# A change to a kernel

A Trainium2 kernel in raw Bass. Each change is traced through the code before it is run; then its result is given, and at the end why.

## The inputs

From the reference program:

~~~python
D_MODEL = 1024
BATCH = 1
SEQ = 256
DEPTH = 1
DEC_BATCH = 8
DEC_SEQ = 4
PAST_LEN = 2048
PAGE_SIZE = 128
POOL_WINDOWS = (2, 4, 8, 16)
POOL_GROUPS = 4
POOL_GROUP_DIM = D_MODEL // 8
D_POOL = POOL_GROUPS * POOL_GROUP_DIM
POOL_BUF = 16 - 1
RET_HEADS = 4
RET_DK = D_MODEL // 8
RET_DV = D_MODEL // 4
D_RET_K = RET_HEADS * RET_DK
D_RET_V = RET_HEADS * RET_DV
RET_CHUNK = 128
ROPE_BASE = 10000.0
IN_WIDTHS = (D_POOL, D_RET_K, D_RET_K, D_RET_V, D_RET_V, D_MODEL, D_MODEL)
D_IN = D_POOL + 2 * D_RET_K + 2 * D_RET_V + 2 * D_MODEL
N_EXPERTS = 64
TOP_K = 8
N_GROUPS = 8
TOPK_GROUPS = 4
D_EXPERT = D_MODEL // 4
ROUTED_SCALE = 2.5
N_MOD = 6
EPS = 1e-6
kernel_name = "hybrid_pool_retention_moe_decode_step"
_drawn_inputs = setup_inputs
def setup_inputs(seed: int = 0) -> dict:
    key = jax.random.key(seed)
    ks = jax.random.split(key, 32)
    nrm = jax.random.normal
    f32 = jnp.float32
    inp = {
        "x_prompt": nrm(ks[0], (BATCH, SEQ, D_MODEL), f32),
        "x_sample": nrm(ks[1], (DEC_BATCH, DEC_SEQ, D_MODEL), f32),
        "c_prompt": nrm(ks[2], (BATCH, D_MODEL), f32),
        "c_sample": nrm(ks[3], (DEC_BATCH, D_MODEL), f32),
        "state_pool": nrm(ks[4], (DEPTH, DEC_BATCH, POOL_BUF, D_POOL), f32),
        "state_ret": 0.5 * nrm(ks[5], (DEPTH, DEC_BATCH, RET_HEADS, RET_DK, RET_DV), f32),
        "w_ada": 0.5 * D_MODEL ** -0.5 * nrm(ks[6], (DEPTH, D_MODEL, N_MOD * D_MODEL), f32),
        "b_ada": 0.01 * nrm(ks[7], (DEPTH, N_MOD * D_MODEL), f32),
        "g_norm1": 1.0 + 0.01 * nrm(ks[8], (DEPTH, D_MODEL), f32),
        "w_in": D_MODEL ** -0.5 * nrm(ks[9], (DEPTH, D_MODEL, D_IN), f32),
        "w_pool_group": POOL_GROUP_DIM ** -0.5 * nrm(ks[10], (DEPTH, POOL_GROUPS, POOL_GROUP_DIM, POOL_GROUP_DIM), f32),
        "pool_scale": 1.0 + 0.1 * nrm(ks[11], (DEPTH, D_POOL), f32),
        "w_branch_pool": D_POOL ** -0.5 * nrm(ks[12], (DEPTH, D_POOL, D_MODEL), f32),
        "w_branch_ret": D_RET_V ** -0.5 * nrm(ks[13], (DEPTH, D_RET_V, D_MODEL), f32),
        "w_out": D_MODEL ** -0.5 * nrm(ks[14], (DEPTH, D_MODEL, D_MODEL), f32),
        "g_norm2": 1.0 + 0.01 * nrm(ks[15], (DEPTH, D_MODEL), f32),
        "w_router": D_MODEL ** -0.5 * nrm(ks[16], (DEPTH, D_MODEL, N_EXPERTS), f32),
        "b_router": 0.01 * nrm(ks[17], (DEPTH, N_EXPERTS), f32),
        "w_exp_gate": D_MODEL ** -0.5 * nrm(ks[18], (DEPTH, N_EXPERTS, D_MODEL, D_EXPERT), f32),
        "w_exp_up": D_MODEL ** -0.5 * nrm(ks[19], (DEPTH, N_EXPERTS, D_MODEL, D_EXPERT), f32),
        "w_exp_down": D_EXPERT ** -0.5 * nrm(ks[20], (DEPTH, N_EXPERTS, D_EXPERT, D_MODEL), f32),
        "w_sh_gate": D_MODEL ** -0.5 * nrm(ks[21], (DEPTH, D_MODEL, D_EXPERT), f32),
        "w_sh_up": D_MODEL ** -0.5 * nrm(ks[22], (DEPTH, D_MODEL, D_EXPERT), f32),
        "w_sh_down": D_EXPERT ** -0.5 * nrm(ks[23], (DEPTH, D_EXPERT, D_MODEL), f32),
        "g_final": 1.0 + 0.01 * nrm(ks[24], (D_MODEL,), f32),
    }
    return inp
def setup_inputs(seed=0):
    import zlib
    import numpy as np
    out = dict(_drawn_inputs(seed))
    spreads = {}
    factors = {}
    for name, (base, spread) in spreads.items():
        noise = np.random.default_rng([zlib.crc32(name.encode()), seed]).standard_normal(out[name].shape)
        drawn = base * np.exp(spread * noise) if base else spread * noise
        out[name] = __import__('jax').numpy.asarray(drawn.astype(out[name].dtype))
    for name, factor in factors.items():
        out[name] = (out[name] * factor).astype(out[name].dtype)
    return out
~~~

## The kernel

This version passes the check below. Parts that the changes do not touch are left out, as marked.

~~~python
import itertools
from contextlib import ExitStack
import numpy as np
import concourse.bass as bass
from concourse import mybir
ALU = mybir.AluOpType
ACT = mybir.ActivationFunctionType
F32 = mybir.dt.float32
F32R = mybir.dt.float32r
I32 = mybir.dt.int32
AX_X = mybir.AxisListType.X
P = 128
D = 1024
KD = D // P
SEQ, DEC_B, DEC_L = 256, 8, 4
NS = DEC_B * DEC_L
T = SEQ + NS
# ... lines 18 to 21 left out
G = 4
DV = 256
# ... lines 24 to 30 left out
DE = 256
SCALE_OUT = 2.5
EPS = 1e-6
BC = 512
RING = 3
# ... lines 36 to 74 left out
Z_U, Z_Q, Z_K, Z_G, Z_A, Z_B = 0, 4, 8, 12, 20, 28
NZ = 36
# ... lines 77 to 143 left out
def bcast(ap, at, n):
    wide = ap.unsqueeze(at)
    shape = list(wide.shape)
    shape[at] = n
    return wide.broadcast_to(shape)
def build(nc, consts, x_prompt, x_sample, c_prompt, c_sample, state_pool, state_ret, w_ada, b_ada, g_norm1,
          w_in, w_pool_group, pool_scale, w_branch_pool, w_branch_ret, w_out, g_norm2, w_router, b_router,
          w_exp_gate, w_exp_up, w_exp_down, w_sh_gate, w_sh_up, w_sh_down, g_final,
# ... lines 152 to 155 left out
    with ExitStack() as ctx:
        def sb(name, shape):
            return ctx.enter_context(nc.sbuf_tensor(name, shape, F32))
        def sb_r(name, shape):
            return ctx.enter_context(nc.sbuf_tensor(name, shape, F32R))
        def sem(name):
            return ctx.enter_context(nc.semaphore(name))
# ... lines 163 to 173 left out
        mixer = ExitStack()
        def mb(name, shape):
            return mixer.enter_context(nc.sbuf_tensor(name, shape, F32))
        ring = mb("ring", [P, RING, KD * BC])
        split = ExitStack()
        t_hi, t_lo = ([split.enter_context(nc.sbuf_tensor(f"t_{name}{j}", [P, KD, P], F32R)) for j in range(4)]
                      for name in ("hi", "lo"))
        x_hi = split.enter_context(nc.sbuf_tensor("x_hi", [P, KD, T], F32R))
        x_lo = split.enter_context(nc.sbuf_tensor("x_lo", [P, KD, T], F32R))
        split.close()
        S = mb("S", [P, G, DEC_B, DV])
        scratch = mb("scratch", [P, 5100])
        v = mb("v", [P, 3, D])
        zT = mb("zT", [P, NZ, T])
        SP0 = mb("SP0", [P, G, DV])
        ktok = mb("ktok", [P, 2, G * P])
        qd = mb("qd", [P, G, CHUNK + NS])
        sT = mb("sT", [P, 2, T])
# ... lines 192 to 197 stand in the diff
            w_gu[j] = sb(f"w_gu{j}", [P, 2, KD, DE])
        for j in (2, 3):
            w_dn[j] = sb(f"w_dn{j}", [P, 2, D])
# ... lines 201 to 203 left out
        shared = ExitStack()
        sh_gu = shared.enter_context(nc.sbuf_tensor("sh_gu", [P, 2, KD, DE], F32))
        sh_dn = shared.enter_context(nc.sbuf_tensor("sh_dn", [P, 2, D], F32))
        shared.close()
# ... lines 208 to 224 left out
        ids = ctx.enter_context(nc.sbuf_tensor("ids", [1, NCH], I32))
        nquads = ctx.enter_context(nc.sbuf_tensor("nquads", [1, 2], I32))
        routing = ExitStack()
        def rb(name, shape):
            return routing.enter_context(nc.sbuf_tensor(name, shape, F32))
# ... lines 230 to 238 left out
        routing.close()
# ... lines 240 to 256 left out
        prow = sT[:, :, :].rearrange("p u t -> p (u t)")[0:DEC_B * PB, 0:G * P]
        LP, LS = SEQ + PB, DEC_L + PB
        PW = LP + DEC_B * LS
# ... lines 260 to 262 left out
        arow_b = hflat[:, 1792:1792 + BC]
# ... lines 264 to 266 left out
        QW = DEC_B * (NS + DEC_L)
        qblk = scratch[:, 2304:2304 + G * QW].rearrange("p (h c) -> p h c", h=G)
        kblk = scratch[:, 3456:3456 + 2 * G * P].rearrange("p (j n) -> p j n", j=2)
        otok = scratch[:, 4480:4480 + DV]
        seq_hot = (zT[0:NSEQ, 8, 0:SEQ], zT[0:NSEQ, 9, 0:NS])
# ... lines 272 to 345 left out
        x_hn = ring_of_six(G)
        x_a, x_ss = [], []
# ... lines 348 to 350 left out
        x_r = ring_of_six(KD)
        x_m = ring_of_six(KD)
# ... lines 353 to 426 left out
        before = list(M.count)
# ... lines 428 to 447 left out
        def m_fill_wait(pe, f, q=None):
            if f[1] > 0:
                pe.wait_ge(mfree[f[0]], later(f, q))
        def m_read_wait(eng, f, q=None):
            eng.wait_ge(mready[f[0]], later((f[0], f[1] + 1), q))
# ... lines 453 to 455 left out
        ring_in = [sem(f"ring_in{i}") for i in range(RING)]
        first_in = [sem(f"first_in{c}") for c in range(2)]
        br_in = [sem(f"br_in{h}") for h in range(2)]
        stored = sem("stored")
        S_ = {}
# ... lines 461 to 467 stand in the diff
        N_ADA_A, N_UQK, N_V, N_FM, N_ADA_B = 4, 3, 2, 6, 8
        n_v = N_ADA_A
        n_uqk = n_v + N_V
# ... lines 471 to 474 left out
        n_br = [n_mix + 7, n_mix + 10]
        n_wo = [n_mix + 11, n_mix + 12]
        x_last = {n_bp: x_a[-1], n_br[0]: x_r[3], n_br[1]: x_r[7], n_wo[0]: x_m[3], n_wo[1]: x_m[7],
# ... lines 478 to 481 left out
        TILES_PER_TURN = 4 * RING
        def raw_tile(t):
            return wblk(N_ADA_A + t // 4)[:, :, t % 4 * P:(t % 4 + 1) * P]
        def slot(n):
            return n % RING
        def wblk(n):
            return ring[:, slot(n), :].rearrange("p (k c) -> p k c", k=KD)
        def arrived(pe, n, more=0):
            if n == n_v:
# ... lines 491 to 496 stand in the diff
            return wada.rearrange("(k p) c -> p k c", p=P)[:, 2 * j:2 * j + 2, bass.ds(AC * g, AC)]
        def cols(w, c0):
            return w.rearrange("(k p) c -> p k c", p=P)[:, :, bass.ds(c0, BC)]
# ... lines 500 to 502 left out
        shared_in = [sem(f"shared_in{j}") for j in range(2)]
# ... lines 504 to 523 left out
        def table(at_, n):
            return ctab[:, at_ - C_TIE:at_ - C_TIE + n]
        N_FRONT_STORES = 1 + 2 + 1 + G
        block = ctx.enter_context(nc.Block())
# ... lines 528 to 531 left out
        def _(sp):
# ... lines 533 to 540 left out
            def used(n):
# ... lines 542 to 547 left out
                if N_ADA_A <= n < n_mix:
                    sp.wait_ge(S_["tile_lo"], 4 * (n - N_ADA_A + 1))
            def stream(n, src):
                if n >= RING:
                    used(n - RING)
                sp.dma_start(slabs(n) if n < N_ADA_A or n in n_ada else wblk(n), src)\
                  .then_inc(ring_in[slot(n)], 16)
            def load_gate_up(dst, wg, wu, arrive):
                sp.dma_start(dst[:, 0, :, :], wg).then_inc(arrive, 16)
                sp.dma_start(dst[:, 1, :, :], wu).then_inc(arrive, 16)
# ... lines 558 to 563 left out
            used(n_v - RING)
            for c in range(2):
                cc = slice(c * BC // 2, (c + 1) * BC // 2)
                sp.dma_start(wblk(n_v)[:, :, cc], cols(win, BC * N_UQK)[:, :, cc]).then_inc(first_in[c], 16)
            for j in range(1, N_V):
                stream(n_v + j, cols(win, BC * (N_UQK + j)))
            sp.dma_start(cst[:, C_COS:NC_COLS], consts[:, C_COS:NC_COLS]).then_inc(ld["consts"], 16)
            sp.dma_start(prow, state_pool[0].rearrange("b r c -> (b r) c")).then_inc(ld["pool"], 16)
            for j in range(N_UQK):
                stream(n_uqk + j, cols(win, BC * j))
# ... lines 574 to 576 left out
            for j in range(N_FM):
                stream(n_fm + j, cols(win, BC * (N_UQK + N_V + j)))
# ... lines 579 to 584 left out
            sp.wait_ge(S_["tile_lo"], N_TILES)
# ... lines 586 to 589 left out
            used(n_bp - RING)
            sp.dma_start(ring[:, slot(n_bp), :].rearrange("p (k c) -> p k c", k=G),
                         w_branch_pool[0].rearrange("(k p) c -> p k c", p=P)).then_inc(ring_in[slot(n_bp)], 16)
# ... lines 593 to 599 left out
            stream(n_br[0], cols(w_branch_ret[0], 0))
            m_drain_wait(sp, x_s1[G - 1])
            sp.dma_start(new_ret_prompt[0, 0].rearrange("h d e -> d h e"), SP0[:, :, :]).then_inc(stored, 16)
            ada_stream(6)
            ada_stream(7)
            for h in range(2):
# ... lines 606 to 616 stand in the diff
                for n in x_ss[h]:
                    m_drain_wait(sp, n)
                sp.dma_start(new_ret_sample[0, :, h].rearrange("b d e -> d b e"), S[:, h, :, :]).then_inc(stored, 16)
            sp.wait_ge(stored, 16 * N_FRONT_STORES)
            sp.dma_start(ctab[:, :], consts[0:E, C_TIE:NC_ALL]).then_inc(ld["tables"], 16)
# ... lines 622 to 627 stand in the diff
                load_gate_up(w_gu[j], *routed(j)[0:2], gu_in[j])
            for j in (2, 3):
                sp.dma_start(w_dn[j][:, :, :], routed(j)[2]).then_inc(dn_in[j], 16)
# ... lines 631 to 637 left out
            def gate_up(e, j):
                load_gate_up(w_gu[j], *e[0:2], gu_in[j])
# ... lines 640 to 681 left out
            for c in range(2):
                sp.wait_ge(S_["y_act"], c + 1)
                sp.wait_ge(S_["y_dve"], c + 1)
                cc = slice(c * BC, (c + 1) * BC)
# ... lines 686 to 688 left out
            for c in range(2):
                sp.dma_start(ys[:, c * BC:(c + 1) * BC], ystage[c * NS:(c + 1) * NS, 2, 0:BC]).then_inc(stored, 16)
            sp.wait_ge(stored, 16 * (N_FRONT_STORES + 4))
        @block.tensor
        def _(pe):
# ... lines 694 to 697 left out
            def sums(r, n, rows, arrive=None):
                fill_wait(pe, r, n)
                for k, row in enumerate(rows):
# ... lines 701 to 757 left out
            def projected(z, t, more=0):
                fill_wait(pe, 0, z, more)
                pe.wait_ge(S_["tile_lo"], t + 1 + more * 4)
                for k in range(KD):
                    if t == 0:
                        pe.wait_ge(S_["x_lo"], k + 1)
                    pe.matmul(out(0, z)[:, 0:T], t_hi[t % 4][:, k, :], x_hi[:, k, :], start=(k == 0), stop=False)
                    pe.matmul(out(0, z)[:, 0:T], t_hi[t % 4][:, k, :], x_lo[:, k, :], start=False, stop=False)
                    last = pe.matmul(out(0, z)[:, 0:T], t_lo[t % 4][:, k, :], x_hi[:, k, :], start=False,
# ... lines 767 to 770 left out
            for j in range(N_V):
                for t, (t0, w) in enumerate(TOK):
                    n = z_v[3 * j + t]
                    fill_wait(pe, 0, n)
                    for f in range(4):
                        row = zT[:, Z_G + 4 * j + f, t0:t0 + w]
# ... lines 777 to 787 left out
            for t, (t0, w) in enumerate([(SEQ - PB, PB), (SEQ, NS)]):
                fill_wait(pe, 0, z_tail[t])
                for g in range(G):
                    last = pe.transpose(out(0, z_tail[t])[0:w, g * P:(g + 1) * P], zT[:, Z_U + g, t0:t0 + w], ident)
# ... lines 792 to 795 left out
            for t, (t0, w) in enumerate(TOK):
                fill_wait(pe, 0, z_kt[t])
                for h in range(G):
                    row = zT[:, Z_K + h, t0:t0 + w]
# ... lines 800 to 806 left out
            def filled(ins, n):
                ins.then_inc(mready[n[0]], 1)
            def mout(n):
                return bank[n[0]]
            def slab(j):
                g, n = j // 4, n_ada[j]
                if j % 4 == 0:
                    m_fill_wait(pe, x_ada[g])
                arrived(pe, n)
                for kk in range(2):
                    k = 2 * (j % 4) + kk
                    for c in range(4):
                        last = pe.matmul(mout(x_ada[g])[c * CQ:(c + 1) * CQ, :], cT[:, k, :],
                                         slabs(n)[:, kk, c * BC:(c + 1) * BC], start=(k == 0), stop=(k == KD - 1))
                if j % 4 < 3:
                    last.then_inc(S_["ada_used"], 1)
                else:
                    filled(last, x_ada[g])
            def turn_rows(g):
                m_fill_wait(pe, x_mod[g])
# ... lines 827 to 829 left out
                filled(last, x_mod[g])
            def features(fills, w, srcT, kt=KD):
                for f, n in enumerate(fills):
                    m_fill_wait(pe, n)
                    for k in range(kt):
# ... lines 835 to 840 stand in the diff
                drain_wait(pe, 0, n)
            drain_wait(pe, 1, y_moda[0])
            m_fill_wait(pe, x_scs)
            for h in range(G):
                last = pe.matmul(mout(x_scs)[0:NS, h * NS:(h + 1) * NS], zT[:, Z_K + h, SEQ:T], zT[:, Z_Q + h, SEQ:T],
                                 start=True, stop=True)
            filled(last, x_scs)
            pe.wait_ge(S_["qd_s"], G)
            for h in range(G + 1):
                if h < G:
                    n = x_sc[h]
                    m_fill_wait(pe, n)
                    for t in range(2):
                        tt = slice(t * P, (t + 1) * P)
                        pe.matmul(mout(n)[:, tt], zT[:, Z_K + h, tt], zT[:, Z_Q + h, tt], start=True, stop=True)
                    filled(pe.matmul(mout(n)[:, SEQ:SEQ + DV], ktok[:, 0, h * P:(h + 1) * P], v[:, 0, h * DV:(h + 1) * DV],
# ... lines 857 to 864 left out
                m_fill_wait(pe, n)
                for et in range(2):
                    e0 = g * DV + et * P
# ... lines 868 to 871 left out
                filled(last, n)
                n = x_s1[g]
                m_fill_wait(pe, n)
                filled(pe.matmul(mout(n)[:, 0:DV], ktok[:, 1, g * P:(g + 1) * P], v[:, 1, g * DV:(g + 1) * DV],
# ... lines 876 to 881 left out
            m_fill_wait(pe, x_cross)
            o = mout(x_cross)
            for b in range(DEC_B):
                for h in range(G):
                    pe.matmul(o[h * NS:(h + 1) * NS, 0:DV], qblk[:, h, b * NS:(b + 1) * NS], S[:, h, b, :],
                              start=(b == 0), stop=False)
            for h in range(G):
                last = pe.matmul(o[h * NS:(h + 1) * NS, 0:DV], sTs[:, h, :], v[0:NS, 2, h * DV:(h + 1) * DV],
                                 start=False, stop=True)
            filled(last, x_cross)
            slab(2)
            m_fill_wait(pe, x_ot)
# ... lines 894 to 896 left out
            filled(last, x_ot)
            pe.wait_ge(ld["wpg"], 16)
            for g in range(G):
                m_fill_wait(pe, x_pg[g])
                pe.wait_ge(S_["pm"], g + 1)
                filled(pe.matmul(mout(x_pg[g])[:, 0:T], wpg[:, g, :], zT[:, Z_U + g, :], start=True, stop=True), x_pg[g])
            slab(3)
            pe.wait_ge(S_["osq"], 1)
            for h in range(G):
                m_fill_wait(pe, x_hn[h])
                for et in range(2):
                    last = pe.matmul(mout(x_hn[h])[:, 0:T], ones, squares[:, G * et + h, :], start=(et == 0), stop=(et == 1))
                filled(last, x_hn[h])
            turn_rows(0)
            def state_update(h):
                for n in x_ss[h]:
                    m_fill_wait(pe, n)
                for j in range(2):
                    for r in range(4):
                        rows = slice(r * NS, (r + 1) * NS)
                        last = pe.matmul(mout(x_ss[h][r])[:, j * DV:(j + 1) * DV], kblk[rows, j, h * P:(h + 1) * P],
                                         v[rows, 2, h * DV:(h + 1) * DV], start=True, stop=True)
                        if j == 1:
                            filled(last, x_ss[h][r])
            arrived(pe, n_bp)
            for n in x_pg:
                m_drain_wait(pe, n)
            wbp = ring[:, slot(n_bp), :].rearrange("p (k c) -> p k c", k=G)
            pe.wait_ge(S_["kbl"], 1)
            for half in range(2):
                features(x_a[4 * half:4 * half + 4], wbp[:, :, half * BC:(half + 1) * BC], hT, kt=G)
# ... lines 928 to 932 left out
            m_drain_wait(pe, x_mod[0])
            m_fill_wait(pe, x_ls)
            for k in range(KD):
# ... lines 936 to 951 stand in the diff
                    m_fill_wait(pe, x_lr)
                    for t, (t0, w) in enumerate(TOK):
                        hot = seq_hot[0][:, t0:t0 + w] if t < 2 else seq_hot[1]
                        last = pe.matmul(mout(x_lr)[0:w, t * E:(t + 1) * E], hot, shift_rows, start=True, stop=True)
                    filled(last, x_lr)
# ... lines 957 to 963 stand in the diff
                pe.wait_ge(S_["xg_p"], k + 2)
                pe.wait_ge(S_["xg_s"], k + 2)
                for r in range(2):
                    last = pe.matmul(mout(x_l0)[r * E:(r + 1) * E, 0:T], wrt[:, k + r, :], x_g[:, k + r, :],
# ... lines 968 to 980 stand in the diff
            pe.wait_ge(S_["x1_sq"], KD)
            filled(pe.matmul(mout(x_n2)[:, 0:T], ones, zT[:, KD - 1, :], start=False, stop=True), x_n2)
            router_pair(KD - 2)
            m_fill_wait(pe, x_lt)
# ... lines 985 to 991 left out
            filled(last, x_lt)
            def shared_gate_up(i, k0, k1):
                m, f = divmod(i, 2)
                if k0 == 0:
                    m_fill_wait(pe, m_sgu[i])
                for k in range(k0, k1):
# ... lines 998 to 1000 left out
                    last = pe.matmul(mout(m_sgu[i])[:, 0:T], sh_gu[:, m, k, f * P:(f + 1) * P],
                                     hT[:, k, :], start=(k == 0), stop=(k == KD - 1))
                if k1 == KD:
                    filled(last, m_sgu[i])
            pe.wait_ge(shared_in[0], 32)
# ... lines 1006 to 1008 left out
            m_fill_wait(pe, m_cnt)
# ... lines 1010 to 1013 left out
            filled(last, m_cnt)
            m_fill_wait(pe, m_rank)
# ... lines 1016 to 1020 left out
            filled(last, m_rank)
            shared_gate_up(1, 2, 4)
            pe.wait_ge(S_["no_s"], 1)
            m_fill_wait(pe, m_ob)
            filled(pe.matmul(mout(m_ob)[0:E, 0:1], cst[0:E, C_UP:C_UP + E], e_no, start=True, stop=True), m_ob)
            shared_gate_up(1, 4, KD)
            pe.wait_ge(S_["tables_s"], 1)
            m_fill_wait(pe, m_ids)
            pe.matmul(mout(m_ids)[0:1, 0:NCH], cst[0:E, C_ENUM:C_ENUM + 1], selc[:, :], start=True, stop=True)
            filled(pe.matmul(mout(m_ids)[0:1, NCH:NCH + 1], ones[0:E, 0:1], e_no, start=True, stop=True), m_ids)
            shared_gate_up(2, 0, 4)
            m_drain_wait(pe, m_rank)
            for n, rows in ((m_keyT, keys), (m_gateT, gates)):
                m_fill_wait(pe, n)
                for t, (t0, w) in enumerate(TOK):
                    last = pe.transpose(mout(n)[0:E, t0:t0 + w], rows[0:w, t, :], ident[0:w, 0:w])
                filled(last, n)
            shared_gate_up(2, 4, KD)
            for n, rows in ((m_keyc, keyT), (m_gatec, gateT)):
                m_fill_wait(pe, n)
                m_drain_wait(pe, m_keyT if n == m_keyc else m_gateT)
                for t, (t0, w) in enumerate(TOK):
                    w = 2 * NS if t == 2 and n == m_keyc else w
                    o = mout(n)[0:w, t * NCH:(t + 1) * NCH]
                    last = pe.matmul(o, rows[:, t0:t0 + w], selc[:, :], start=True, stop=(n != m_keyc))
                    if n == m_keyc:
                        last = pe.matmul(o, ones[0:E, 0:w], selb[:, :], start=False, stop=True)
                filled(last, n)
            shared_gate_up(3, 0, KD)
            for t, (t0, w) in enumerate(TOK):
                for c in range(2):
                    n = m_hx[2 * t + c]
                    m_fill_wait(pe, n)
# ... lines 1054 to 1056 left out
            pe.wait_ge(shared_in[1], 16)
            m_drain_wait(pe, m_sgu[2])
            m_drain_wait(pe, m_sgu[3])
            for k in range(KD):
                m_fill_wait(pe, m_sd[k])
# ... lines 1062 to 1065 left out
            def gather(n, c, width, q=None):
                m_fill_wait(pe, n, q)
# ... lines 1068 to 1075 left out
            def scatter(fills, ks, buf, q):
                for k in ks:
                    m_fill_wait(pe, fills[k], q)
# ... lines 1079 to 1081 left out
            def expert_turn(turn, n_next, q=None, final=False):
                for s in range(len(turn.kinds)):
# ... lines 1084 to 1088 left out
                    m_fill_wait(pe, turn.g[s], q)
# ... lines 1090 to 1101 left out
                    m_fill_wait(pe, turn.t[s], q)
# ... lines 1103 to 1106 left out
                    m_fill_wait(pe, turn.h[s], q)
# ... lines 1108 to 1119 left out
                    for n in turn.c[s]:
                        m_fill_wait(pe, n, q)
# ... lines 1122 to 1145 left out
            def summed(k):
                if k == 0:
                    m_fill_wait(pe, m_nf, all_turns)
# ... lines 1149 to 1152 left out
            def turned(k):
                c, kk = divmod(k, 4)
                pe.wait_ge(S_["yT"], k + 1)
                for t in range(2):
                    if kk == 0:
                        m_fill_wait(pe, m_y[2 * c + t], all_turns)
# ... lines 1159 to 1161 left out
                if k == 0:
                    m_fill_wait(pe, m_y[4], all_turns)
# ... lines 1164 to 1178 left out
            m_fill_wait(pe, m_cols, all_turns)
# ... lines 1180 to 1184 left out
        def _(act):
            def copy(dst, src, **kw):
                return act.activation(dst, src, ACT.Copy, **kw)
# ... lines 1188 to 1199 left out
            for k in range(KD):
                read_wait(act, 0, z_x[k])
                freed(copy(xT[:, k, :], src(0, z_x[k])[:, 0:T]), 0, z_x[k])
            root(0, z_n1, D, rstd[:, :])
            ada_rows(z_ara)
            def tile_high(t, turn=0):
                if t % 4 == 0:
                    arrived(act, N_ADA_A + t // 4, turn * 16)
                if t == 2:
                    act.wait_ge(first_in[1], 16)
                copy(t_hi[t % 4][:, :, :], raw_tile(t)).then_inc(S_["tile_hi"], 1)
            tile_high(0)
            for k in range(KD):
                act.wait_ge(S_["h1"], k + 1)
                copy(x_hi[:, k, :], hT[:, k, :]).then_inc(S_["x_hi"], 1)
            for t in range(1, 4):
                tile_high(t)
            for t, n in enumerate([*z_vt, *z_uqk]):
                read_wait(act, 0, n)
                freed(copy(zT[:, Z_G + t if t < 8 else Z_U + t - 8, :], src(0, n)[:, 0:T]), 0, n)
                tile_high(t + 4)
                if t in (15, 19):
                    z0, j0, name = (Z_Q, 0, "swap_q") if t == 15 else (Z_K, G, "swap_k")
                    act.wait_ge(S_["x_lo"], KD)
                    for m in z_uqk[j0 + 4:j0 + 8]:
                        drain_wait(act, 0, m)
                    for h0, h1 in ((0, P // 2), (P // 2, 0)):
                        act.dma_start(hT[h0:h0 + P // 2, j0:j0 + G, :], zT[h1:h1 + P // 2, z0:z0 + G, :])\
                           .then_inc(ld[name], 16)
            for j in range(N_V):
                for t, (t0, w) in enumerate(TOK):
# ... lines 1231 to 1233 left out
                    freed(copy(v[0:w, t, j * BC:(j + 1) * BC], src(0, n)[0:w, :]), 0, n)
            read_wait(act, 0, z_pool)
            freed(copy(stT[:, :, :].rearrange("p g r -> p (g r)"), src(0, z_pool)[:, 0:480]), 0, z_pool)
            for t, w in enumerate([PB, NS]):
                read_wait(act, 0, z_tail[t])
                freed(copy(ptail[0:w, t, :], src(0, z_tail[t])[0:w, :]), 0, z_tail[t])
            for j, n in enumerate(z_fm):
                read_wait(act, 0, n)
                freed(act.activation(zT[:, Z_G + j, :], src(0, n)[:, 0:T], ACT.Silu if j < 8 else ACT.Sigmoid), 0, n)
# ... lines 1243 to 1250 left out
            def o_rows(h):
                return zT[:, Z_Q + h:Z_Q + h + G + 1:G, :]
            for h in range(G):
                n = x_o[h]
                m_read_wait(act, n)
                copy(o_rows(h)[:, :, 0:SEQ], msrc(n)[:, :].rearrange("p (e t) -> p e t", e=2))
# ... lines 1257 to 1259 left out
            mfreed(copy(otok, msrc(x_cross)[:, 0:DV]), x_cross)
            m_read_wait(act, x_ot)
            turned = msrc(x_ot)[:, 0:DV].rearrange("p (r t) -> p r t", r=KD)
            act.activation(squares[:, :, SEQ:T], turned, ACT.Square).then_inc(S_["osq"], 1)
            mfreed(copy(zT[:, Z_Q:Z_Q + KD, SEQ:T], turned), x_ot)
# ... lines 1265 to 1268 left out
            def ada_row(g):
                m_read_wait(act, x_ada[g])
                mfreed(copy(arow_b, msrc(x_ada[g])[:, :]), x_ada[g])
            def m_root(n, mean_of, dst):
                m_read_wait(act, n)
                mfreed(act.activation(dst, msrc(n)[:, 0:T], ACT.Sqrt, scale=1.0 / mean_of, bias=eps_col[:, 0:1]), n)
# ... lines 1275 to 1289 stand in the diff
            m_root(x_n2, D, rstd[:, :])
            m_read_wait(act, x_l0)
            mfreed(copy(halves, msrc(x_l0)[:, 0:T]), x_l0)
            act.activation(zT[:, Z_B + 2, 0:1], eps_col[:, 0:1], ACT.Sigmoid)
# ... lines 1294 to 1305 left out
            for t, (t0, w) in enumerate(TOK):
                for c in range(2):
# ... lines 1308 to 1310 left out
                    copy(dst, strided(msrc(n)[0:w, :])).then_inc(S_["yh_s"], 1)
            for k in range(KD):
                m_read_wait(act, m_sd[k])
                mfreed(copy(acc[:, k, :], msrc(m_sd[k])[:, 0:T]), m_sd[k])
            def slots_in(n, c, width, q=None):
                m_read_wait(act, n, q)
                mfreed(copy(xsel[:, 2 * c:2 * c + 2, 0:width],
                            msrc(n)[:, 0:2 * width].rearrange("p (k s) -> p k s", k=2)), n)
            def expert_turn(turn, n_next, q=None, final=False):
                for s in range(len(turn.kinds)):
# ... lines 1321 to 1324 left out
                    mfreed(copy(hidT[:, :, :].rearrange("p f s -> p (f s)"), msrc(turn.h[s])[:, 0:4 * C]), turn.h[s])
# ... lines 1326 to 1328 left out
                    for c in range(2):
                        n = turn.c[s][c]
                        m_read_wait(act, n, q)
                        act.activation(yh[:, c * BC:(c + 1) * BC], msrc(n)[:, :], ACT.Copy, scale=gslot[buf][:, 0:1])\
# ... lines 1333 to 1354 left out
            for c in range(2):
                m_read_wait(act, m_y[2 * c], all_turns)
                act.activation(ystage[:, 0, c * BC:(c + 1) * BC], msrc(m_y[2 * c])[:, :], ACT.Copy, scale=ycol[:, 0:1])\
                   .then_inc(S_["y_act"], 1)
            m_read_wait(act, m_y[4], all_turns)
            act.activation(ystage[0:2 * NS, 2, 0:BC], msrc(m_y[4])[0:2 * NS, :], ACT.Copy, scale=ycol[0:2 * NS, 2:3])\
# ... lines 1361 to 1384 left out
        def _(dve):
# ... lines 1386 to 1411 left out
            def mod_rows(rows_at, g):
                by_block = lambda ap: ap.rearrange("p (c f) s -> p c f s", c=4)
                rows = slice(16 * g, 16 * g + 16)
# ... lines 1415 to 1423 left out
            for k in range(KD):
                drain_wait(dve, 0, z_x[k])
                dve.tensor_tensor(zT[:, k, :], xT[:, k, :], xT[:, k, :], ALU.mult).then_inc(S_["xT_sq"], 1)
# ... lines 1427 to 1432 left out
            def tile_low(t, turn=0):
                dve.wait_ge(S_["tile_hi"], turn * TILES_PER_TURN + (t + 1))
                dve.tensor_tensor(t_lo[t % 4][:, :, :], raw_tile(t), t_hi[t % 4][:, :, :].bitcast(F32), ALU.subtract)\
                   .then_inc(S_["tile_lo"], 1)
            def row_low(k):
                dve.wait_ge(S_["x_hi"], k + 1)
                dve.tensor_tensor(x_lo[:, k, :], hT[:, k, :], x_hi[:, k, :].bitcast(F32), ALU.subtract)\
                   .then_inc(S_["x_lo"], 1)
# ... lines 1441 to 1477 left out
            def pool_group(g):
# ... lines 1479 to 1488 left out
                for s in range(g + 1):
                    cur = sums_[s % 2]
                    sh, lo = 1 << s, (2 << s) - 1
# ... lines 1492 to 1500 left out
                dve.scalar_tensor_tensor(us, prev[1][:, :, PB:LS], 1.0 / WINDOWS[g], us, ALU.mult, ALU.subtract)\
# ... lines 1502 to 1511 left out
            def masked(h):
# ... lines 1513 to 1517 left out
                mfreed(dve.tensor_copy(SP0[:, h, :], msrc(n)[:, SEQ:SEQ + DV]), n)
            def next_state(h):
                m_read_wait(dve, x_s1[h])
                m_drain_wait(dve, x_sc[h])
                mfreed(dve.scalar_tensor_tensor(SP0[:, h, :], SP0[:, h, :], s_dec[h], msrc(x_s1[h])[:, 0:DV],
# ... lines 1523 to 1527 left out
            dve.tensor_copy(qblk[:, :, :].rearrange("p h (b c) -> p h b c", b=DEC_B)[:, :, :, 0:DEC_L],
                            qd[:, :, CHUNK:CHUNK + NS].rearrange("p h (b l) -> p h b l", b=DEC_B)).then_inc(S_["qblk"], 1)
# ... lines 1530 to 1541 left out
            def under_gate(h):
                m_drain_wait(dve, x_hn[h])
                u = zT[:, Z_U + h, :]
                link(dve.reciprocal(u, u))
                gg = zT[:, Z_G + 2 * h:Z_G + 2 * h + 2, :]
                link(dve.tensor_tensor(gg, gg, bcast(u, 1, 2), ALU.mult))
                dve.tensor_tensor(gg, gg, zT[:, Z_Q + h:Z_Q + h + G + 1:G, :], ALU.mult).then_inc(S_["gated"], 1)
            def state_added(h):
                for r in range(4):
                    n = x_ss[h][r]
# ... lines 1552 to 1555 left out
            def a_gated(j):
                m_read_wait(dve, x_a[j])
                a = zT[:, Z_A + j, :]
# ... lines 1559 to 1562 left out
            for h in range(G):
# ... lines 1564 to 1566 left out
                if h == G - 1:
                    dve.wait_ge(S_["gated"], G)
                    dve.tensor_copy(seq_hot[0], ident[0:NSEQ, 0:1].broadcast_to([NSEQ, SEQ])).then_inc(S_["stack"], 1)
                    dve.tensor_copy(seq_hot[1].rearrange("s (b l) -> s b l", b=DEC_B),
                                    bcast(ident[0:NSEQ, 1:NSEQ], 2, DEC_L)).then_inc(S_["stack"], 1)
                    dve.tensor_tensor(stack, ident[:, 0:E], ident[:, E:2 * E], ALU.add).then_inc(S_["stack"], 1)
                if h % 2 == 1:
                    for j in range(2 * (h - 1), 2 * (h - 1) + 4):
# ... lines 1575 to 1580 stand in the diff
                mfreed(dve.tensor_tensor(b, b, msrc(x_r[j])[:, 0:T], ALU.mult), x_r[j])
# ... lines 1582 to 1587 stand in the diff
            dve.scalar_tensor_tensor(gs2[:, :, :], modT[:, 4 * KD:5 * KD, :], 1.0,
                                     bcast(vecT[:, V_G2:V_G2 + KD], 2, NSEQ), ALU.add, ALU.mult).then_inc(S_["stack"], 1)
            by_seq = lambda ap: ap.rearrange("p (b l) -> p b l", b=DEC_B)
            def residual(z, k):
                m_read_wait(dve, z)
                m = msrc(z)
                tmp = zT[:, Z_B + 3, NS * k:NS * (k + 1)]
# ... lines 1595 to 1600 left out
                dve.tensor_tensor(zT[:, k, :], xT[:, k, :], xT[:, k, :], ALU.mult).then_inc(S_["x1_sq"], 1)
                dve.tensor_tensor(by_seq(x_g[:, k, SEQ:T]), by_seq(xT[:, k, SEQ:T]),
                                  bcast(gs2[:, k, 1:NSEQ], 2, DEC_L), ALU.mult).then_inc(S_["xg_s"], 1)
                if 0 < k < KD - 1:
                    dve.wait_ge(S_["x1_sq"], k + 1)
                    if k > 1:
# ... lines 1607 to 1616 stand in the diff
            dve.memset(sc_s[:, :, :], 0.5).then_inc(S_["router_set"], 1)
            m_read_wait(dve, x_lt)
            dve.reciprocal(cols_rstd[:, 0:2], msrc(x_lt)[:, 3 * E:3 * E + 2]).then_inc(S_["lt_s"], 1)
# ... lines 1620 to 1645 left out
            link(dve.tensor_scalar(gfill, gmask, 1.0, -LOW, ALU.subtract, ALU.mult))
# ... lines 1647 to 1679 left out
            link(dve.tensor_tensor(e_more, e_cnt, e_cap, ALU.subtract))
# ... lines 1681 to 1688 left out
            link(dve.tensor_scalar(later, cst[0:E, C_OVER:C_OVER + OVER], e_ob, None, ALU.subtract))
# ... lines 1690 to 1724 left out
            for t, (t0, w) in enumerate(TOK):
                for c in range(2):
# ... lines 1727 to 1729 left out
                    hi, lo = (xh[:, t, :], xl[:, t, :]) if t < 2 else (xs[0:NS, :], xs[NS:2 * NS, :])
# ... lines 1731 to 1871 left out
    for i, shape in enumerate(_OUTS):
# ... lines 1873 to 1876 left out
~~~

## The check

Each version is built for the chip and then run in the instruction-level simulator with its race detector on. The run must end, and the outputs must be finite and agree with the reference within bounds. A version can fail by a data race, a semaphore race, a deadlock, NaN or inf, wrong values, a read of memory that it has not written, or a refusal by the build. The simulator fills memory that was never written with NaN and refuses most reads of bytes that still belong to an earlier tile.

## Change 1, to the kernel above

~~~diff
--- before.py
+++ after.py
@@ -192,6 +192,19 @@
         stT = mb("stT", [P, G, DEC_B * PB])
         ptail = mb("ptail", [NS, 2, G * P])
         mixer.close()
+        mixer_r = ExitStack()
+        def mr(name, shape, kind=F32R):
+            return mixer_r.enter_context(nc.sbuf_tensor(name, shape, kind))
+        ring_lo = mr("ring_lo", [P, RING, KD * BC])
+        mr("under_S", [P, G, DEC_B, DV], F32)
+        under_hi = mr("under_hi", [P, KD, T])
+        merged_hi = mr("merged_hi", [P, KD, T])
+        mr("under_scratch", [P, 5100 - 2 * KD * T], F32)
+        w_hi = [mr(f"w_hi{j}", [P, KD, P]) for j in range(3)]
+        mr("under_zT", [P, Z_G, T], F32)
+        under_lo = mr("under_lo", [P, KD, T])
+        merged_lo = mr("merged_lo", [P, KD, T])
+        mixer_r.close()
         w_gu = [None] * 5
         w_dn = [None] * 5
         for j in (2, 3):
@@ -461,7 +474,7 @@
         for name in ("eps", "ada_used", "xT_sq", "h1", "rot", "qd_s", "pm", "kbl", "osq", "qblk",
                      "gated", "merged", "x1_p", "xg_p", "xg_s", "x1_sq", "acc_s", "stack", "ls_s", "lr_s", "l0_s", "lt_s", "logit",
                      "rstd_s", "h2_m", "h2_p", "h2_s", "scored", "cleared", "router_set", "x1_whole", "x2_part", "x2_done", "x2_sq", "yT", "col_s", "gates_s", "yh_s", "sg_s", "xh_s", "y_act", "y_dve",
-                     "tile_hi", "tile_lo", "x_hi", "x_lo",
+                     "tile_hi", "tile_lo", "x_hi", "x_lo", "mix_hi", "mix_lo", "under_hi", "under_lo", "merged_hi", "merged_lo",
                      "sel_s", "no_s", "chunks_s", "tables_s", "oh_s", "ohg_s", "zero_s"):
             S_[name] = sem(name)
         dve_chain = sem("dve_chain")
@@ -491,6 +504,12 @@
                 pe.wait_ge(first_in[0], 16)
             else:
                 pe.wait_ge(ring_in[slot(n)], 16 * (n // RING + (n < n_v or slot(n) != slot(n_v))) + more)
+        def mix_tile(t):
+            n = n_br[t // 4] if t < 8 else n_wo[t // 4 - 2]
+            return wblk(n)[:, :, t % 4 * P:(t % 4 + 1) * P]
+        def mix_tile_lo(t):
+            n = n_br[t // 4] if t < 8 else n_wo[t // 4 - 2]
+            return ring_lo[:, slot(n), :].rearrange("p (k c) -> p k c", k=KD)[:, :, t % 4 * P:(t % 4 + 1) * P]
         def slabs(n):
             return ring[:, slot(n), :].rearrange("p (k c) -> p k c", k=2)
         def ada_slabs(g, j):
@@ -606,11 +625,6 @@
                 m_read_wait(sp, x_r[2 * h + 1])
                 sp.dma_start(wblk(n_br[1])[:, :, h * BC // 2:(h + 1) * BC // 2],
                              cols(w_branch_ret[0], BC)[:, :, h * BC // 2:(h + 1) * BC // 2]).then_inc(br_in[h], 16)
-            m_read_wait(sp, x_hn[G - 1])
-            m_read_wait(sp, x_ss[G - 1][3])
-            load_gate_up(sh_gu, w_sh_gate[0].rearrange("(k p) f -> p k f", p=P),
-                         w_sh_up[0].rearrange("(k p) f -> p k f", p=P), shared_in[0])
-            sp.dma_start(sh_dn[:, :, :], w_sh_down[0].rearrange("(f p) d -> p f d", p=P)).then_inc(shared_in[1], 16)
             for j in range(2):
                 stream(n_wo[j], cols(w_out[0], BC * j))
             for h in range(G):
@@ -622,6 +636,10 @@
             load_gate_up(w_gu[0], *routed(0)[0:2], gu_in[0])
             for j in range(2):
                 sp.dma_start(w_dn[j][:, :, :], routed(j)[2]).then_inc(dn_in[j], 16)
+            m_read_wait(sp, x_m[KD - 1])
+            load_gate_up(sh_gu, w_sh_gate[0].rearrange("(k p) f -> p k f", p=P),
+                         w_sh_up[0].rearrange("(k p) f -> p k f", p=P), shared_in[0])
+            sp.dma_start(sh_dn[:, :, :], w_sh_down[0].rearrange("(f p) d -> p f d", p=P)).then_inc(shared_in[1], 16)
             m_read_wait(sp, x_n2)
             load_gate_up(w_gu[1], *routed(1)[0:2], gu_in[1])
             for j in (2, 3):
@@ -835,6 +853,17 @@
                         last = pe.matmul(mout(n)[:, 0:T], w[:, k, f * P:(f + 1) * P], srcT[:, k, :],
                                          start=(k == 0), stop=(k == kt - 1))
                     filled(last, n)
+            def in_halves(n, t, hi, lo, lo_made, rows):
+                m_fill_wait(pe, n)
+                pe.wait_ge(S_["mix_lo"], t + 1)
+                w_lo = mix_tile_lo(t)
+                for k in range(KD):
+                    if t % 8 == 0 and k % rows == 0:
+                        pe.wait_ge(S_[lo_made], k // rows + 1)
+                    pe.matmul(mout(n)[:, 0:T], w_hi[t % 3][:, k, :], hi[:, k, :], start=(k == 0), stop=False)
+                    pe.matmul(mout(n)[:, 0:T], w_hi[t % 3][:, k, :], lo[:, k, :], start=False, stop=False)
+                    last = pe.matmul(mout(n)[:, 0:T], w_lo[:, k, :], hi[:, k, :], start=False, stop=(k == KD - 1))
+                filled(last, n)
             for n in z_v:
                 drain_wait(pe, 0, n)
             for n in z_kt:
@@ -936,16 +965,9 @@
                 last = pe.matmul(mout(x_ls)[0:NSEQ, 0:E], modT[:, 3 * KD + k, :], wrt[:, k, :],
                                  start=(k == 0), stop=(k == KD - 1))
             filled(last, x_ls)
-            pe.wait_ge(S_["gated"], G)
             for j in range(2):
-                if j == 0:
-                    arrived(pe, n_br[0])
-                    features(x_r[0:4], wblk(n_br[0]), zT[:, Z_G:Z_G + KD, :])
-                else:
-                    for h in range(2):
-                        pe.wait_ge(br_in[h], 16)
-                        features(x_r[4 + 2 * h:6 + 2 * h], wblk(n_br[1])[:, :, h * BC // 2:(h + 1) * BC // 2],
-                                 zT[:, Z_G:Z_G + KD, :])
+                for t in range(4 * j, 4 * j + 4):
+                    in_halves(x_r[t], t, under_hi, under_lo, "under_lo", 2)
                 if j == 0:
                     pe.wait_ge(S_["stack"], 3)
                     m_drain_wait(pe, x_ls)
@@ -957,7 +979,6 @@
                     slab(6)
                     slab(7)
             turn_rows(1)
-            pe.wait_ge(S_["merged"], KD)
             def router_pair(k):
                 if k == 0:
                     m_fill_wait(pe, x_l0)
@@ -968,13 +989,10 @@
                                      start=(k == 0), stop=(k == KD - 2))
                 if k == KD - 2:
                     filled(last, x_l0)
-            for j in range(2):
-                arrived(pe, n_wo[j])
-                for f in range(4):
-                    at_ = 4 * j + f
-                    features(x_m[at_:at_ + 1], wblk(n_wo[j])[:, :, f * P:(f + 1) * P], zT[:, Z_A:Z_A + KD, :])
-                    if at_ in (3, 5, 7):
-                        router_pair(at_ - 3)
+            for f in range(KD):
+                in_halves(x_m[f], 8 + f, merged_hi, merged_lo, "merged_lo", 1)
+                if f in (3, 5, 7):
+                    router_pair(f - 3)
             m_fill_wait(pe, x_n2)
             pe.wait_ge(S_["acc_s"], KD - 2)
             pe.matmul(mout(x_n2)[:, 0:T], ones, sq_sum, start=True, stop=False)
@@ -1275,15 +1293,38 @@
             ada_row(0)
             for h in range(G):
                 m_root(x_hn[h], DV, zT[:, Z_U + h, :])
-            act.wait_ge(S_["gated"], G)
+            def mix_high(t):
+                if t in (0, 8, 12):
+                    arrived(act, n_br[0] if t == 0 else n_wo[t // 4 - 2])
+                if t in (4, 6):
+                    act.wait_ge(br_in[t // 2 - 2], 16)
+                if t > 2:
+                    m_read_wait(act, x_r[t - 3] if t < 11 else x_m[t - 11])
+                copy(w_hi[t % 3][:, :, :], mix_tile(t)).then_inc(S_["mix_hi"], 1)
+            for h in range(G):
+                act.wait_ge(S_["gated"], h + 1)
+                copy(under_hi[:, 2 * h:2 * h + 2, :], zT[:, Z_G + 2 * h:Z_G + 2 * h + 2, :]).then_inc(S_["under_hi"], 1)
+            for t in range(3):
+                mix_high(t)
             m_read_wait(act, x_ls)
             mfreed(copy(shift_rows, msrc(x_ls)[0:NSEQ, 0:E]), x_ls)
+            def merged_high(j):
+                act.wait_ge(S_["merged"], j + 1)
+                copy(merged_hi[:, j, :], zT[:, Z_A + j, :]).then_inc(S_["merged_hi"], 1)
+            for j in range(3):
+                mix_high(j + 3)
+                merged_high(j)
             m_read_wait(act, x_lr)
             copy(shift_tok[:, 0:2, :].rearrange("p t e -> p (t e)"), msrc(x_lr)[:, 0:2 * E])
             mfreed(copy(shift_tok[0:NS, 2, :], msrc(x_lr)[0:NS, 2 * E:3 * E]), x_lr)
             ada_row(1)
+            for j in range(3, KD):
+                mix_high(j + 3)
+                merged_high(j)
             act.wait_ge(S_["stack"], 4)
             for k in range(KD):
+                if k < 5:
+                    mix_high(11 + k)
                 act.wait_ge(S_["x1_p"], k + 1)
                 act.activation(x_g[:, k, 0:SEQ], xT[:, k, 0:SEQ], ACT.Copy, scale=gs2[:, k, 0:1])\
                    .then_inc(S_["xg_p"], 1)
@@ -1575,6 +1616,22 @@
                         a_gated(j)
                     state_added(h - 1)
                     state_added(h)
+            def mix_low(t):
+                dve.wait_ge(S_["mix_hi"], t + 1)
+                dve.tensor_tensor(mix_tile_lo(t), mix_tile(t), w_hi[t % 3][:, :, :].bitcast(F32), ALU.subtract)\
+                   .then_inc(S_["mix_lo"], 1)
+            def merged_low(j):
+                dve.wait_ge(S_["merged_hi"], j + 1)
+                dve.tensor_tensor(merged_lo[:, j, :], zT[:, Z_A + j, :], merged_hi[:, j, :].bitcast(F32), ALU.subtract)\
+                   .then_inc(S_["merged_lo"], 1)
+            mix_low(0)
+            for h in range(G):
+                hh = slice(2 * h, 2 * h + 2)
+                dve.wait_ge(S_["under_hi"], h + 1)
+                dve.tensor_tensor(under_lo[:, hh, :], zT[:, Z_G + 2 * h:Z_G + 2 * h + 2, :],
+                                  under_hi[:, hh, :].bitcast(F32), ALU.subtract).then_inc(S_["under_lo"], 1)
+            mix_low(1)
+            mix_low(2)
             for j in range(KD):
                 m_read_wait(dve, x_r[j])
                 b = zT[:, Z_B + j, :]
@@ -1582,6 +1639,10 @@
                 m_drain_wait(dve, x_r[j])
                 m_drain_wait(dve, x_a[j])
                 dve.tensor_tensor(zT[:, Z_A + j, :], zT[:, Z_A + j, :], b, ALU.add).then_inc(S_["merged"], 1)
+                if j > 0:
+                    merged_low(j - 1)
+                mix_low(j + 3)
+            merged_low(KD - 1)
             turned_rows(1)
             for g in range(2):
                 m_drain_wait(dve, x_mod[g])
@@ -1607,10 +1668,11 @@
                         dve.wait_ge(S_["acc_s"], k - 1)
                     dve.tensor_tensor(sq_sum, zT[:, 0, :] if k == 1 else sq_sum, zT[:, k, :], ALU.add)\
                        .then_inc(S_["acc_s"], 1)
-            dve.wait_ge(S_["merged"], KD)
             dve.wait_ge(S_["stack"], 4)
             for k in range(KD):
                 residual(x_m[k], k)
+                if k < 5:
+                    mix_low(11 + k)
             dve.wait_ge(stored, 16 * N_FRONT_STORES)
             dve.memset(gsc[:, :, 8:12], LOW)
             dve.memset(etop[:, :, :], LOW)
~~~

### Trace

1. Hunks in order.
 - Allocation: `mixer_r` lays `ring_lo`, `under_S`, `under_hi`, `merged_hi`, `under_scratch`, `w_hi[0..2]`, `under_zT`, `under_lo`, `merged_lo` from the base that `mixer` used, then closes.
 - Six new semaphores; `mix_tile(t)` and `mix_tile_lo(t)` index `ring` and `ring_lo`.
 - SP: the `sh_gu`/`sh_dn` loads move from before the `n_wo` streams to after the `w_dn[0..1]` loads, now behind `x_m[KD-1]`; the waits on `x_hn[G-1]` and `x_ss[G-1][3]` go.
 - PE: `in_halves` replaces `features` for `x_r` and `x_m`; the `gated`, `merged`, `br_in` and `arrived` waits go.
 - ACT: `mix_high`, `under_hi` and `merged_high` copies.
 - DVE: `mix_low`, `under_lo`, `merged_low`; the wait on `merged` before the residuals goes.

2. Layout in bytes per partition. `mixer` has `ring` 3*4096*4 = 49152, `S` 32768, `scratch` 20400, `v` 3*1024*4 = 12288, then `zT`. `mixer_r` has `ring_lo` 49152, `under_S` 32768, `under_hi` and `merged_hi` 9216 each plus 492*4 = 1968, which is 20400, then three `w_hi` of 4096 = 12288, then 12*288*4 = 13824 for `zT` rows 0 to 11. So `ring_lo` is `ring`, `w_hi[j]` is `v[:, j, :]`, `under_lo` is `zT` rows 12..19 (`Z_G`) and `merged_lo` is rows 20..27 (`Z_A`). The low halves are formed in place. No peak grows, since `mixer` already spans these bytes.

3. Operand legality. `w_hi`, `under_hi`, `merged_hi` are F32R written by an ACT copy, and the lows are F32R written by a VectorE subtract with `.bitcast(F32)`. These are the forms of `t_hi`, `t_lo`, `x_hi`, `x_lo`. The in-place subtract has identical input and output addresses and two tensor inputs; the Trainium skill's vector page says that `tensor_tensor` cannot split one tensor over both ports, so the partial-overlap hazard of 2x_2P does not arise.

4. Ring reuse. Does `br_in` data land on lows still being read? Half 0 of `n_br[1]` covers tiles 4 and 5, over tiles 0 and 1 of `n_br[0]`; SP first executes `m_read_wait(sp, x_r[2 * h + 1])`, that is `x_r[1]`, whose matmuls have read lows 0 and 1. Half 1 waits for `x_r[3]`. ACT waits for `br_in[0]` at t=4 and `br_in[1]` at t=6. For t=8 and 12 it waits through `arrived`. These close.

5. Progress. Trip j=0 on DVE: read `x_r[0]`, raise `merged` to 1, then `mix_low(3)` wants `mix_hi` 4. ACT's `mix_high(3)` wants `x_r[0]` ready, which needs `mix_lo` 1 and `under_lo` up to 4, all given before trip 0. Trip j=3: `mix_low(6)` wants `mix_hi` 7, which follows `x_lr` and `ada_row(1)` on ACT; PE reaches both after `x_r[3]`, which needs `mix_lo` 4, given in trip 0. Trip 7: `mix_low(10)` wants `mix_hi` 11, behind `x_r[7]` and `n_wo[0]`; SP can stream the latter after slab 6. Then `merged_low(7)` raises `merged_lo` to 8 and `x_m[0]` runs. With k=4, `mix_high(15)` wants `x_m[4]` and `mix_low(15)` gives the `mix_lo` 16 that `x_m[7]` needs. No cycle appears.

6. Moved shared loads. `sh_gu` lies somewhere in the region freed by `mixer` (lines 201 to 203 are left out). `m_read_wait(sp, x_m[KD - 1])` follows the last matmul that reads `under_hi`, `merged_hi`, `w_hi`, and PE passed `state_update` and `x_hn` before. The removed waits are covered. PE later waits for `shared_in`, and SP's intervening stores do not depend on it.

7. First writes into `scratch`. `under_hi` covers floats 0..2303; ACT has run `m_root(x_hn[h])` for all h, so the PE reads for `x_hn` are complete. `merged_hi` covers 2304..4607, over `qblk`, `kblk` (3456..4479) and part of `otok`. `merged_high(0)` waits for `merged` 1, so `x_r[0]` is done, which on PE comes after every `state_update` (the skill says that matmuls complete in program order). These close.

8. First writes into `v`. Who reads `v` last? `state_update(h)` on PE: `v[rows, 2, h * DV:(h + 1) * DV]` for r = 0..3, all 128 partitions. That is `w_hi[2]`. ACT writes it in `for t in range(3): mix_high(t)` with t=2. In `mix_high`, `if t > 2` guards the only wait on a PE fill, so t=2 makes none; t=0 waits for `n_br[0]` alone.
 What orders ACT after `state_update(3)`? ACT has waited for `gated` up to 4. DVE's `under_gate(3)` raises that after `m_drain_wait(dve, x_hn[3])`. PE fills `x_hn` before `turn_rows(0)`, while the `state_update` calls come after it: their fills are consumed by `state_added`, and `state_added(2)` and `state_added(3)` stand after `dve.wait_ge(S_["gated"], G)` in the trip h=3. So `gated` 4 reveals nothing of `x_ss[2]` or `x_ss[3]`.

9. Could the DMA of `n_br[0]` carry the order? SP streams it through `used(n_br[0] - RING)`. The body of `used` and lines 593 to 599 are left out. The printed table gives `n_bp: x_a[-1]` as last reader of the branch slot. Even a wait on `x_a[-1]` would not cover `state_update(2)` or `(3)`; DVE consumes `x_a[4..7]` before `state_added(2)`. The printed SP waits on `x_ss` come later: the removed `m_read_wait(sp, x_ss[G - 1][3])` stood after the `n_br[1]` halves, and the drains before the `S` stores are later still. Nothing printed orders `state_update(3)` before `n_br[0]`.

10. The wait that would order it is `m_read_wait(act, x_ls)`: `x_ls` follows the state updates on PE. In the new ACT code it stands after the three `mix_high` calls, so ACT can write `v[:, 2, :]` while PE still has the second half of it to read. `w_hi[0]` and `w_hi[1]` cover `v[:, 0:2, :]`, read for `x_sc`, `x_o` and `x_s1`, which precede `x_hn` on PE, so only t=2 is exposed.

11. Weighing. Slots, counts, progress and aliases of `ring`, `scratch` and `zT` close. The open access is ACT's copy into `w_hi[2]` against PE's moving-operand reads of `v[:, 2, :]` in `state_update(2)` and `(3)`: two engines, the same SBUF bytes, no printed wait between. A race detector would report it even where the timing leaves the values intact. The residual doubt lies in the left-out SP and PE lines. The forecast is a data race.

Verdict before the run: it fails with a data race (chance of passing: 17 in 100).

### Result

The version failed with a data race.

~~~text
RaceCondition: Single-core race (core 0)
WRITE(w_hi2) without proper synchronization with prior op READ(v) which is PE instruction #1400, but this WRITE is only synchronized with PE instructions through #1395.
Prior Instruction I-2334 :  PE Matmult out=[dt.float32@bank7_set+256:[[512, 128], [1, 256]]] in=[dt.float32@v_set+2560:[[3072, 32], [1, 256]], dt.float32@scratch_set+4224:[[5100, 32], [1, 128]]] start_tensor_calc=True stop_tensor_calc=True tile_size=(32, 128) tile_position=(0, 0)  update:S[mready7]++1
Current Instruction I-5090 : ACT Activation out=[dt.float32r@w_hi2_set:[[1024, 128], [1, 1024]]] in=[dt.float32@ring_set+4352:[[12288, 128], [512, 8], [1, 128]], 0, 1, 0] func=ActivationFunctionType.Copy  update:S[mix_hi]++1
~~~

## Trying a fix

Steps 8 and 10 found this fault. PE #1400 reads `v_set+2560` and `scratch_set+4224`: `state_update(2)`, r=0, j=1. ACT's I-5090 writes `w_hi2` while ordered only through #1395. The repair makes ACT wait for `x_ss[G - 1][3]`, the last matmul that reads `v[:, 2, :]`.

~~~diff
--- before.py
+++ after.py
@@ -1305,4 +1305,5 @@
                 act.wait_ge(S_["gated"], h + 1)
                 copy(under_hi[:, 2 * h:2 * h + 2, :], zT[:, Z_G + 2 * h:Z_G + 2 * h + 2, :]).then_inc(S_["under_hi"], 1)
+            m_read_wait(act, x_ss[G - 1][3])
             for t in range(3):
                 mix_high(t)
~~~

The fill of `x_ss[3][3]` is completed by the last read of `v[:, 2, :]`, and PE finishes in order, so the write to `w_hi[2]` comes after every such read. DVE's `state_added` stands before `mix_low(0)`, so the new wait should close no cycle. The risk is a second fault hidden behind this one, in left-out views of `zT` or `scratch` or in the moved shared loads. A pass is more likely than not. Chance of passing: 70 in 100.

The patched version passed the check.

The patch cures the fault: with the wait in place the simulator reports no race and no deadlock (the patched version was not run on a chip). It orders a little more than needed, since `mix_high(0)` and `mix_high(1)` now wait too, though `w_hi[0]` and `w_hi[1]` lie on `v[:, 0:2, :]`. Their overlap with the state updates is given up. The pass did not bear out the forecast's worry about a hidden second fault.

## Why change 1 failed

The rule, from the overview page of the Trainium skill, is that engines run in parallel and unsynchronised access to the same memory is a hazard. Before the change the printed ACT copies into `v` were those that fill it, before the state updates, and the shared loads waited for `x_ss[G - 1][3]`. A chip could feed rounded weights into the state update; not run.

The trace in hindsight. The forecast was right. Step 8 decided it, since `gated` 4 says nothing of `x_ss[2]`, and step 10's account of the half still to be read agrees with the message. Steps 6, 7, 9 and 10 rest partly on left-out lines: the place of the `state_update` calls, the body of `used`, and the shared buffers' base. The result settles step 9's doubt: no left-out wait supplied the order. The patched version's pass shows that step 5's progress argument and the aliases of `ring`, `scratch` and `zT` held in the simulator.

To carry over. When new buffers are laid over a freed region, find the last reader or writer of the bytes under each buffer of a rotation, and check that the writer's first trips, which a guard such as `t > 2` exempts from waiting, are ordered after it.
